# Transformer block: modulated norms, gated mixers, Strassen-style squared-ReLU feed-forward, final RMS norm

A Trainium2 kernel in Tile, and a series of changes to it. Each change is traced through the code, then its result is given.

The kernel records the engine instructions as ops of a `Program`, with their output and input views, and `schedule` replays the ops in a modelled order into the tile layer, which places the semaphores. Activations live in fixed ranges of SBUF slots that rings hand out by name, and PSUM banks are handed out by `bank`; `Mem` and `Region` record which op reads or writes which bytes. The large matmuls split each operand into a high and a low part and add three products in PSUM. The mixers run over two halves of the tokens, then `feed_forward` runs three blocks of two token groups, with seven-product block multiplication except in the down product of the last block's last slab pair, which is `plain`. For each group, `square` collects the squares of the eight accumulators, `rms_row` turns their sum into a row factor, and `final` multiplies by that factor and by `nrm` and stores `yT`.

## The inputs

The reference program's inputs, by name, type and shape:

~~~text
x_prompt: float32 [1, 2048, 1024]
x_sample: float32 [1, 32, 1024]
c_prompt: float32 [1, 1024]
c_sample: float32 [1, 1024]
state_conv: float32 [1, 1, 3, 1536]
state_delta: float32 [1, 1, 4, 128, 128]
ada_w: float32 [1, 1024, 6144]
ada_b: float32 [1, 6144]
norm_mix_g: float32 [1, 1024]
norm_ffn_g: float32 [1, 1024]
w_in: float32 [1, 1024, 3080]
sgu_norm_g: float32 [1, 512]
sgu_w: float32 [1, 4, 128, 128]
sgu_b: float32 [1, 4, 128]
conv_w: float32 [1, 4, 1536]
dt_bias: float32 [1, 4]
a_log: float32 [1, 4]
dn_norm_g: float32 [1, 128]
w_out: float32 [1, 1024, 1024]
w_up: float32 [1, 1024, 4096]
w_down: float32 [1, 4096, 1024]
final_norm_g: float32 [1024]
~~~

## The kernel

This version passes the check below. Parts that the changes do not touch are left out, as marked.

~~~python
import heapq
import numpy as np
import concourse.bass as bass
import concourse.tile as tile
from concourse import mybir
F32 = mybir.dt.float32
F32R = mybir.dt.float32r
AF = mybir.ActivationFunctionType
ALU = mybir.AluOpType
ET = mybir.EngineType
PSUM = bass.MemoryType.PSUM
DRAM = bass.MemoryType.DRAM
P = 128
D = 1024
KT = 8
NP_ = 2048
NS = 32
T = NP_ + NS
H = 4
EPS = 1e-6
NEG = -1.0e30
GROUPS = [[(0, 512), (512, 512)], [(0, 400), (400, 400), (800, 256)]]
T0 = [0, 1024]
TW = [1024, 1056]
CHUNKS = [list(range(0, 8)), list(range(8, 17))]
WZ = 260
GB = [348, 348, 344]
FT = [0, 696, 1392]
G = 348
NB = 3
SETTLE = 6
SLABW = 8 * WZ
NC_ = 17
SLOT = 1056
HALF = 528
NSLOT = 28
PE, DVE, ACT, POOL, DMA, NONE = range(6)
TABLES = {AF.Silu: "silu", AF.Gelu_apprx_tanh: "gelu", AF.Exp: "exp", AF.Ln: "ln"}
DMA_LATENCY = 3500
LATENCY = {(PE, DVE): 230, (PE, ACT): 230, (PE, POOL): 230, (DVE, PE): 380, (DVE, DVE): 130, (DVE, ACT): 160,
           (DVE, POOL): 190, (DVE, DMA): 150, (ACT, PE): 370, (ACT, DVE): 175, (ACT, ACT): 180, (ACT, POOL): 210,
           (ACT, DMA): 150, (POOL, PE): 390, (POOL, DVE): 100, (POOL, ACT): 130, (POOL, POOL): 130, (POOL, DMA): 100}
PORT = 100
CHAIN, INV, LOCAL, EVAC, GEMM, IDLE = range(6)
ORDER = [list(range(10)), [0, 2, 3, 4, 5, 6, 7, 1, 8, 9]]
def segs(hf, g):
    o, w = GROUPS[hf][g]
    if hf == 1 and g == 2:
        return [(0, w - NS, 0), (w - NS, NS, 1)]
    return [(0, w, 0)]
class Mem:
    def __init__(self, n, p=P, whole=False):
        self.arr = np.empty((n, p), np.uint8)
        self.reads, self.writes = [], []
        self.all = Region(self.arr) if whole else None
    def view(self, lo, shape, real):
        n = int(np.prod(shape[1:]))
        a = self.arr[lo : lo + n].reshape(tuple(shape[1:]) + (self.arr.shape[1],))
        a = np.moveaxis(a, -1, 0)[: shape[0]]
        return View(self, a, a, real, ())
    def read(self, reg, i, preds):
        preds.update(j for r, j in self.writes if r.meets(reg))
        self.reads.append((reg, i))
# ... lines 64 to 75 left out
    def __init__(self, a):
        self.a = a
        self.lo = a.__array_interface__["data"][0]
        self.hi = self.lo + sum((n - 1) * s for n, s in zip(a.shape, a.strides)) + 1
        self.dense = self.hi - self.lo == a.size
    def covers(self, o):
        return self.dense and self.lo <= o.lo and o.hi <= self.hi
    def meets(self, o):
        if self.lo >= o.hi or o.lo >= self.hi:
            return False
        return (self.dense and o.dense) or np.shares_memory(self.a, o.a)
class View:
    def __init__(self, mem, reg, sh, real, steps):
        self.mem, self.reg, self.sh, self.real, self.steps = mem, reg, sh, real, steps
    @property
    def region(self):
        return self.mem.all or Region(self.reg)
    @property
    def whole(self):
        return self.mem.all is not None
    @property
    def shape(self):
        return self.sh.shape
    @property
    def n(self):
        return int(np.prod(self.sh.shape[1:]))
    def step(self, name, sh, reg, *a, **k):
        return View(self.mem, reg, sh, self.real, self.steps + ((name, a, k),))
    def __getitem__(self, ix):
        sh = self.sh[ix]
        return self.step("__getitem__", sh, sh if self.reg is self.sh else self.reg, ix)
# ... lines 107 to 129 left out
    def bc(self, shape):
        return self.step("broadcast_to", np.broadcast_to(np.uint8(0), shape), self.reg, list(shape))
    def pbc(self, n):
        return self.step("partition_broadcast", np.broadcast_to(np.uint8(0), (n,) + self.shape), self.reg, n)
    def f32(self):
        return self.step("bitcast", self.sh, self.reg, F32)
    @property
    def ap(self):
        x = self.real()
        for name, a, k in self.steps:
            x = getattr(x, name)(*a, **k)
        return x
def R(x):
    return x.ap if isinstance(x, View) else x
class Op:
    __slots__ = ("eng", "cost", "lat", "fn", "npred", "succ", "prio", "table", "port", "ready", "start")
    def __init__(self, eng, cost, lat, fn, prio, table):
        self.eng, self.cost, self.lat, self.fn, self.prio, self.table = eng, cost, lat, fn, prio, table
        self.npred, self.succ, self.ready, self.start = 0, [], 0.0, 0.0
class Program:
    def __init__(self):
        self.ops = []
        self.prio = EVAC
    def at(self, prio):
        prog = self
        class At:
            def __enter__(self):
                self.old, prog.prio = prog.prio, prio
            def __exit__(self, *a):
                prog.prio = self.old
        return At()
# ... lines 161 to 178 left out
    def schedule(self):
# ... lines 180 to 190 left out
        def release(i, t):
# ... lines 192 to 194 left out
            else:
                heapq.heappush(wait[o.eng], (t, i))
        def finish(i, start, end):
            o = ops[i]
            o.start = start
            order.append((start, i))
            for j in o.succ:
                s = ops[j]
                s.ready = max(s.ready, end + o.lat + LATENCY.get((o.eng, s.eng), 0.0))
                s.npred -= 1
                if s.npred == 0:
                    release(j, s.ready)
# ... lines 207 to 214 left out
        while True:
            best = None
            for e in range(5):
# ... lines 218 to 223 left out
                if wait[e]:
                    at, i = wait[e][0]
                    at = max(free[e], at, shared if ops[i].port else 0.0)
                    t = at if t is None else min(t, at)
# ... lines 228 to 231 left out
            t, e = best
            while wait[e] and wait[e][0][0] <= t:
                i = heapq.heappop(wait[e])[1]
                heapq.heappush(ready[e][ops[i].port], key[i])
# ... lines 236 to 257 left out
class Kern:
    def __init__(self, tc, i, o):
        self.tc, self.nc, self.i, self.o = tc, tc.nc, i, o
        self.p = Program()
    def act(self, out, in_, func, scale=None, bias=None, accum=None):
        nc = self.nc
        c = (52 if in_.whole else 94) + 0.833 * out.n
        kw = {}
        for name, v in (("scale", scale), ("bias", bias), ("accum_out", accum)):
            if v is not None:
                kw[name] = v
                c += 93 if isinstance(v, View) else 0
        self.p.op(ACT, c, lambda: nc.scalar.activation(out=R(out), in_=R(in_), func=func, **{k: R(v) for k, v in kw.items()}),
                  [out, accum], [in_, scale, bias], table=TABLES.get(func))
    def _e(self, eng):
        return self.nc.gpsimd if eng == POOL else self.nc.vector
    def tt(self, out, a, b, op, eng=DVE):
        n = out.n
        if eng == DVE:
            c = 68 + 1.042 * n
        elif op == ALU.pow:
            c = 300 + 165 * n
        else:
            c = 150 + (1.65 if op == ALU.mult and n < 300 else 2.1) * n
        e = self._e(eng)
        self.p.op(eng, c, lambda: e.tensor_tensor(out=R(out), in0=R(a), in1=R(b), op=op), [out], [a, b])
    def stt(self, out, a, s, b, op0, op1):
        nc = self.nc
        c = 68 + 1.042 * out.n + (62 if isinstance(s, View) else 0)
        self.p.op(DVE, c, lambda: nc.vector.scalar_tensor_tensor(out=R(out), in0=R(a), scalar=R(s), in1=R(b), op0=op0, op1=op1),
                  [out], [a, s, b])
    def ts(self, out, a, s1, op0, s2=None, op1=None, eng=DVE):
        kw = {} if op1 is None else {"op1": op1}
        c = 68 + (1.042 if a.whole else 0.521) * out.n + 62 * sum(isinstance(s, View) for s in (s1, s2))
        if eng == POOL:
            c = 150 + 1.5 * out.n
        e = self._e(eng)
        self.p.op(eng, c, lambda: e.tensor_scalar(out=R(out), in0=R(a), scalar1=R(s1), scalar2=R(s2), op0=op0, **kw),
                  [out], [a, s1, s2])
# ... lines 297 to 303 left out
    def fill(self, out, value, eng=POOL):
        e = self._e(eng)
        self.p.op(eng, 100 + out.n, lambda: e.memset(R(out), value), [out], [])
    def transpose32(self, out, in_):
        nc = self.nc
        self.p.op(DVE, 68 + 1.042 * out.n, lambda: nc.vector.transpose(R(out), R(in_)), [out], [in_])
    def dma(self, out, in_, n=None):
        nc = self.nc
        v = out if isinstance(out, View) else in_
        b = 4 * int(np.prod(v.shape)) if n is None else n
        x = b / 360
        self.p.op(DMA, max(500, x), lambda: nc.sync.dma_start(out=R(out), in_=R(in_)), [out], [in_], lat=DMA_LATENCY + min(0, x - 500))
    def mms(self, calls, cost):
        nc = self.nc
        def fn():
            for out, l, r, kw in calls:
                nc.tensor.matmul(R(out), R(l), R(r), **kw)
        shape = (calls[0][1].shape[0], calls[0][1].n)
        self.p.op(PE, cost, fn, [c[0] for c in calls], [x for c in calls for x in c[1:3]], table=shape)
    def mm(self, out, lhsT, rhs, cost=None, start=True, stop=True, **kw):
        c = cost or 9 + 4 * rhs.n / 2.4
        self.mms([(out, lhsT, rhs, dict(start=start, stop=stop, **kw))], c)
    def tr(self, out, in_, ident):
        nc = self.nc
        self.p.op(PE, 114, lambda: nc.tensor.transpose(R(out), R(in_), R(ident)), [out], [in_, ident])
    def mm3(self, ps, wh, wl, ah, al, first, last, **kw):
        self.mms([(ps, wh, ah, dict(start=first, stop=False, **kw)), (ps, wh, al, dict(start=False, stop=False, **kw)),
                  (ps, wl, ah, dict(start=False, stop=last, **kw))], 3 * (0.443 * ps.n + 5))
    def sbuf(self, name, shape, dtype=F32):
        t = self.per.tile(list(shape), dtype, name=name)
        return Mem(int(np.prod(shape[1:]))).view(0, shape, lambda: t)
    def dram(self, name, shape, dtype=F32):
        t = self.dr.tile(list(shape), dtype, name=name)
        return Mem(int(np.prod(shape[1:])), shape[0]).view(0, shape, lambda: t)
    def slot(self, s, lo, shape):
        n = int(np.prod(shape[1:]))
        assert lo + n <= SLOT, (s, lo, shape)
        box = self.slots[s]
        def real():
            x = box["t"][: shape[0], lo : lo + n]
            if len(shape) == 3:
                x = x.rearrange("p (a b) -> p a b", a=shape[1])
            if len(shape) == 4:
                x = x.rearrange("p (a b c) -> p a b c", a=shape[1], b=shape[2])
            return x
        return box["m"].view(lo, shape, real)
    def era(self, s, dtype):
        box = self.slots[s]
        def fn():
            box["t"] = self.slp.tile([P, SLOT], dtype, tag=f"s{s}", name=f"s{s}")
        self.p.op(NONE, 0.0, fn, [box["m"].view(0, (P, SLOT), None)], [])
    def bank(self, tag):
        ring = self.banks[tag]
        b = ring.pop(0)
        ring.append(b)
        cell = {}
        def fn():
            cell["t"] = self.psp.tile([P, 512], F32, tag=f"b{b}", name=f"{tag}{b}")
        v = self.bmem[b].view(0, (P, 512), lambda: cell["t"])
        self.p.op(NONE, 0.0, fn, [v], [])
        return v
    def ring(self, tag, places, shape):
        self.rings[tag] = [(s, lo) for s, lo in places]
        self.rshape[tag] = shape
    def new(self, tag, shape=None):
        r = self.rings[tag]
        s, lo = r.pop(0)
        r.append((s, lo))
        return self.slot(s, lo, shape or self.rshape[tag])
    def half(self, tag, w=512):
        return self.new(tag, (P, w))
    def slab(self, src, n):
# ... lines 376 to 378 left out
        def fn():
            cell["h"] = self.slabs.tile([P, SLABW], F32R, tag=f"wh{k}", name="wh")
            cell["l"] = self.slabs.tile([P, SLABW], F32R, tag=f"wl{k}", name="wl")
# ... lines 382 to 403 left out
    def next_slab(self):
        cur = self.sn
        self.sn = self.slab(*self.sq.pop(0)) if self.sq else None
        return cur
    def run(self):
        tc, nc = self.tc, self.nc
        engines = {ET.PE, ET.DVE, ET.Activation, ET.Pool, ET.SP}
        with (
            tc.tile_pool(name="per", bufs=1) as self.per,
            tc.tile_pool(name="slabs", bufs=1, reuse_waits="tile") as self.slabs,
            tc.tile_pool(name="slots", bufs=1, reuse_waits="tile") as self.slp,
            tc.tile_pool(name="dram", bufs=1, space=DRAM) as self.dr,
            tc.tile_pool(name="ps", bufs=1, space=PSUM) as self.psp,
# ... lines 417 to 424 left out
    def setup(self):
# ... lines 426 to 477 left out
        self.mask = sl(14, 512, (P, P))
        for n, ring in enumerate(("sml", "smc", "smv")):
            rg(ring, [(14, 640 + 48 * n + 16 * e) for e in range(3)], (P, 16))
        self.wsT = sl(15, 0, (P, H, P))
# ... lines 482 to 484 left out
        def small(name, shape, s=16):
            v = sl(s, pos[0], shape)
            pos[0] += v.n
            setattr(self, name, v)
# ... lines 489 to 527 left out
    def startup(self):
        i, c = self.i, self.dma
        c(self.craw, i["cT"])
        self.act(self.cs, self.craw, AF.Silu)
        self.fill(self.ones, 1.0, DVE)
        self.fill(self.mhalf, -0.5, DVE)
        xr = [[8, 9, 10, 11], [4, 5, 7, 12]]
# ... lines 535 to 537 left out
        def stats(g):
            acc = row[g]
            self.act(acc, x[g][0], AF.Square)
            for k in range(1, KT):
                sq = self.half("E")
                self.act(sq, x[g][k], AF.Square)
                self.tt(acc, acc, sq, ALU.add, DVE if g == 0 or k % 2 else POOL)
            self.rms_row([acc], 512, acc)
        load(0)
        k1 = self.slot(13, 512, (P, 248))
        c(k1, i["k1"])
        self.adab = k1[:, :96].re("p (j k q) -> p j k q", j=6, k=KT)
        self.cp(self.nrm, k1[:, 96:120].re("p (n k) -> p n k", n=3))
        self.cp(self.ident, k1[:, 120:248])
        stats(0)
# ... lines 553 to 572 left out
    def consts(self):
        i = self.i
        ld = lambda v, src: self.dma(v, src, 4 * int(np.prod(v.shape)))
        bc = lambda v, n: self.dma(v, i[n].partition_broadcast(P))
        with self.p.at(GEMM):
            ld(self.wsT, i["wsT"])
            self.fill(self.wsT[64:128, :, 0:64], 0.0)
# ... lines 580 to 604 left out
    def ada_first(self, f, ps):
        ws = []
        for e in range(2):
            w = self.new("ada")
            self.dma(w, self.i["ada0"][f, :, 1024 * e : 1024 * e + 1024])
            ws.append(w)
        for e in range(2):
            self.mms([(ps[32 * s : 32 * s + 2, :256], self.cs[:, 4 * e + s, :], ws[e][:, 256 * s : 256 * s + 256],
                       dict(start=(e == 0), stop=(e == 1), tile_position=(0, 32 * s), skip_group_check=True))
                      for s in range(4)], 480)
        ar = self.arow[:, 256 * (f % 2) : 256 * (f % 2) + 256]
        self.act(ar, ps[:, :256], AF.Copy)
        for e in range(2):
            self.tr(ps[:, 256 + 128 * e : 384 + 128 * e], ar[:, 128 * e : 128 * e + 128], self.ident)
        m = self.modc[:, 0:2, f]
        for s in range(4):
            part = ps[:, 256:512].re("p (e s r) -> p e s r", e=2, s=4)[:, :, s, 0:2]
            self.tt(m, part, self.adab[:, 0:2, f] if s == 0 else m, ALU.add)
        self.ts(self.a1[:, f], m[:, 1], 1.0, ALU.add, self.nrm[:, 0, f : f + 1], ALU.mult)
    def ada(self, j, tag, bank):
        ps = self.bank(bank)
        self.fill(ps, 0.0, DVE)
        for k2 in range(0, KT, 2):
            calls = []
            for k in (k2, k2 + 1):
                ws = []
                for e in range(2):
                    w = self.new(tag)
                    self.dma(w, self.i["adaw"][j - 1, k, :, 1024 * e : 1024 * e + 1024])
                    ws.append(w)
                calls += [(ps[32 * s : 32 * s + 2, :], self.cs[:, k, :], ws[s // 2][:, 512 * (s % 2) : 512 * (s % 2) + 512],
                           dict(start=(k == 0), stop=(k == KT - 1), tile_position=(0, 32 * s), skip_group_check=True))
                          for s in range(4)]
            self.mms(calls, 1750)
        self.act(self.arow, ps, AF.Copy)
        pt = self.bank(bank)
        for b in range(4):
            self.tr(pt[:, 128 * b : 128 * b + 128], self.arow[:, 128 * b : 128 * b + 128], self.ident)
        sel = pt.re("p (b s r) -> p b s r", b=4, s=4)[:, :, :, 0:2]
        v = lambda t: t[:, 2 * j : 2 * j + 2].re("p e (f b) q -> p b (e f) q", f=2)
        for b in range(4):
            self.tt(v(self.modc)[:, b], sel[:, b], v(self.adab)[:, b], ALU.add)
    def scale_col(self, out, kind, n):
        for q in range(2):
            self.stt(out[:, :, q], self.modc[:, kind, :, q], 1.0, self.nrm[:, n, :], ALU.add, ALU.mult)
    def rms_row(self, acc, w, out):
        ps = self.bank("M")
        pieces = [min(e, w - P) for e in range(0, w, P)]
        n = len(pieces)
        calls = []
        for c, e in enumerate(pieces):
            for b, a in enumerate(acc):
                calls.append((ps[:, c : c + 1], a[:, e : e + P], self.ones[:, 0:1],
                              dict(start=(b == 0), stop=(b == len(acc) - 1))))
        self.mms(calls, 230 * len(calls))
        r = self.rcol[0]
        self.rcol.append(self.rcol.pop(0))
        self.ts(r[:, :n], ps[:, :n], 1.0 / D, ALU.mult, EPS, ALU.add)
        self.tt(r[:, :n], r[:, :n], self.mhalf[:, :n], ALU.pow, POOL)
        pr = self.bank("M")
        for c, e in enumerate(pieces):
            self.tr(pr[:, e : e + P], r[:, c : c + 1].bc((P, P)), self.ident)
        if out is None:
            return pr[:, :w]
        self.act(out, pr[:, :w], AF.Copy)
        return out
    def rsqrt_small(self, r, m):
        p, n = m.shape
        self.tt(r, m, self.mhalf[:p, :n], ALU.pow, POOL)
    def x_src(self, hf):
        return lambda k, o, w: self.i["xT"][k, :, T0[hf] + o : T0[hf] + o + w]
    def x_stats(self, hf):
        for g, (o, w) in enumerate(GROUPS[hf]):
            acc = self.xacc[:, :w]
            for k in range(KT):
                x = self.half("E", w)
                self.dma(x, self.x_src(hf)(k, o, w))
                if k == 0:
                    self.act(acc, x, AF.Square)
                else:
                    self.act(x, x, AF.Square)
                    self.tt(acc, acc, x, ALU.add, POOL)
            self.rms_row([acc], w, acc)
            for k in range(KT):
                x = self.half("E", w)
                self.dma(x, self.x_src(hf)(k, o, w))
                self.h_value(hf, g, k, x, acc, self.a1, 0)
                self.dma(self.h1_d[k][:, o : o + w], x)
    def h_tile(self, hf, g, k, x, r, a, kind):
        o, w = GROUPS[hf][g]
        bh, bl = self.BH[k][:, o : o + w], self.BL[k][:, o : o + w]
        self.h_value(hf, g, k, x, r, a, kind)
        self.split(bh, bl, x)
    def split(self, bh, bl, x, eng=DVE):
        self.act(bh, x, AF.Copy)
        self.tt(bl, x, bh.f32(), ALU.subtract, eng)
    def h_value(self, hf, g, k, x, r, a, kind):
        self.tt(x, x, r, ALU.mult, POOL if k % 3 == 2 else DVE)
        for so, sw, q in segs(hf, g):
            s = slice(so, so + sw)
            c, b = a[:, k, q : q + 1], self.modc[:, kind, k, q : q + 1]
            if k % 4 == 1 and not kind:
                self.ts(x[:, s], x[:, s], c, ALU.mult, b, ALU.add, POOL)
            elif kind or k % 4 == 3:
                self.act(x[:, s], x[:, s], AF.Identity, scale=c, bias=b)
            else:
                self.ts(x[:, s], x[:, s], c, ALU.mult, b, ALU.add)
# ... lines 712 to 724 left out
    def mixers(self):
        for hf in range(2):
            self.v_stage(hf)
            with self.p.at(CHAIN):
                self.gates(hf)
            fm = ["k0", "q0", "v0", "k1", "q1", "v1", "k2", "q2", "v2", "k3", "q3", "v3"]
            have, due = 0, []
            for s in ORDER[hf][:8]:
                wh, wl = self.next_slab()
                if hf == 0 and s == 2:
                    self.x_stats(1)
                for m in range(2):
                    if s < 2:
                        for g in range(1 - hf, len(GROUPS[hf])):
                            self.z_out(hf, g, 2 * s + m, self.gemm(hf, g, wh, wl, m))
                        have += 1
                    else:
                        name = fm[2 * (s - 2) + m]
                        self.qkv_tile(hf, name, wh, wl, m)
                        if name[0] == "v":
                            self.delta(hf, int(name[1]))
                            due.append(int(name[1]))
                    while due and due[0] < have:
                        with self.p.at(CHAIN):
                            self.delta_chain(hf, due.pop(0))
            self.u_stage(hf)
            if hf == 0:
                for g in range(len(GROUPS[1])):
                    self.load_group(1, g, self.h1_d)
        for q in range(2):
            self.dma(self.o["conv"][q], self.cvo[:, q])
        for hf in range(2):
            for g in range(len(GROUPS[hf])):
                self.load_group(hf, g, self.mix_d[hf])
            if hf == 0:
# ... lines 760 to 763 left out
    def chunk(self, c):
        return (c * P, P) if c < 16 else (NP_, NS)
    def tok_mm(self, ps, c, hf, wh, wl, n):
# ... lines 767 to 770 left out
        for k in range(KT):
            hh, hl = self.BH[k][:, t0 : t0 + w], self.BL[k][:, t0 : t0 + w]
            out = ps[:w, :n]
            self.mms([(out, hh, wv[:, k], dict(start=(k == 0), stop=False)), (out, hl, wv[:, k], dict(start=False, stop=False)),
                      (out, hh, lv[:, k], dict(start=False, stop=(k == KT - 1)))], 3 * (0.443 * n + 5))
    def gemm_k(self, ps, wh, wl, m, hf, g, k):
        o, w = GROUPS[hf][g]
        n = slice(256 * k + 128 * m, 256 * k + 128 * m + 128)
        with self.p.at(GEMM):
            self.mm3(ps, wh[:, n], wl[:, n], self.BH[k][:, o : o + w], self.BL[k][:, o : o + w], k == 0, k == KT - 1)
    def gemm(self, hf, g, wh, wl, m):
# ... lines 782 to 785 left out
    def v_stage(self, hf):
# ... lines 787 to 793 left out
        cs = CHUNKS[hf]
        for part, chunks in enumerate((cs[:4], cs[4:])):
            va = [self.v_tile(hf, c, 0, *first) for c in chunks]
            if part == 1:
# ... lines 798 to 800 left out
    def v_tile(self, hf, c, s, wh, wl):
        _, w = self.chunk(c)
        ps = self.bank("g")
        with self.p.at(GEMM):
            self.tok_mm(ps, c, hf, wh, wl, WZ)
        self.cp(self.ab[:w, s, c, :], ps[:w, 256:260])
# ... lines 807 to 810 left out
    def gate_tile(self, c, vg):
# ... lines 812 to 817 left out
        for e in range(2):
            self.stt(vg[e][:w], vg[e][:w], r, self.sgug[:w, 256 * e : 256 * e + 256], ALU.mult, ALU.mult)
            if c == 16:
                self.dma(self.o["sv"][:, 256 * e : 256 * e + 256], vg[e][:w])
        pt = self.bank("M")
        with self.p.at(LOCAL):
            for g in range(H):
                self.mm(pt[:, g * w : g * w + w], vg[g // 2][:w, 128 * (g % 2) : 128 * (g % 2) + 128], self.wsT[:w, g, :w])
# ... lines 826 to 830 left out
    def gates(self, hf):
        cs = slice(CHUNKS[hf][0], CHUNKS[hf][-1] + 1)
        n = len(CHUNKS[hf])
        tm = lambda: self.new("gt")[:, :, :n]
        b = self.ab[:, 0, cs].re("p c h -> p h c")
        a = self.ab[:, 1, cs].re("p c h -> p h c")
        e = tm()
        self.act(e, b, AF.Exp, scale=-1.0)
        self.ts(e, e, 1.0, ALU.add)
        nc = self.nc
# ... lines 841 to 910 left out
    def batches(self, hf):
        return [(b, [2 * b, 2 * b + 1]) for b in (range(0, 4) if hf == 0 else range(4, 8))] + ([(8, [16])] if hf else [])
# ... lines 913 to 918 left out
    def delta_local(self, hf, h, nb):
# ... lines 920 to 933 left out
        for b, cl in self.batches(hf):
            n = len(cl)
            t0, w = self.chunk(cl[0])
            W = n * w
# ... lines 938 to 985 left out
    def load_chunks(self, kq, src, t0, W):
        self.dma(kq[:, :, :W], src[:, :, t0 : t0 + W])
        if W == NS:
            self.dma(kq[:, :, W:P], src[:, :, t0 + W - P : t0])
    def pk_parts(self, n, w):
        if n == 2:
            return [(slice(0, P), slice(0, 3), slice(0, 256))]
        return [(slice(0, w), slice(0, 1), slice(0, w)), (slice(0, w), slice(1, 3), slice(0, P))]
    def delta_inv(self, hf, h, nb):
# ... lines 995 to 997 left out
        M = nb[:, :1024].re("p (c i) -> p c i", c=8)
# ... lines 999 to 1082 left out
    def delta_chain(self, hf, h):
        c0 = CHUNKS[hf][0]
        nch = len(CHUNKS[hf])
        S = self.S[h]
        bat = self.batches(hf)
        def load(b, cl):
            n = len(cl)
            t0, w = self.chunk(cl[0])
            W = n * w
# ... lines 1092 to 1101 left out
        for bi in range(len(bat)):
# ... lines 1103 to 1105 left out
            if n == 1:
                self.dma(self.o["dp"][h], S)
                S = self.Ss
# ... lines 1109 to 1141 left out
    def delta_out(self, hf, h, cl, of, so, f, t1):
        n = len(cl)
        t0, w = self.chunk(cl[0])
        W = n * w
# ... lines 1146 to 1197 left out
    def ffn_places(self):
        rg = self.ring
        e = [(s, G * e) for s in (25, 26, 27, 22, 23, 21, 3) for e in range(3)]
        for tag, n in (("fe", 6), ("fs", 2), ("fx", 1), ("fp", 1), ("fu", 2), ("fv", 1), ("fr", 3), ("fk", 4)):
            rg(tag, e[:n], (P, G))
            e = e[n:]
        self.spare = e
    def piece(self, tag, b):
        return self.new(tag, (P, GB[b]))
    def fsegs(self, b, g):
        w = GB[b]
        return [(0, w - NS, 0), (w - NS, NS, 1)] if (b, g) == (NB - 1, 1) else [(0, w, 0)]
    def span(self, b, g):
        t0 = FT[b] + GB[b] * g
        return slice(t0, t0 + GB[b])
    def h2_values(self, b):
        r = [self.piece("fs", b) for _ in range(2)]
        for g in range(2):
            self.dma(r[g], self.r2_d[:, self.span(b, g)])
        for k in range(4):
            h = []
            for kk in (k, k + 4):
                for g in range(2):
                    x = self.piece("fe", b)
                    self.dma(x, self.x2_d[kk][:, self.span(b, g)])
                    self.tt(x, x, r[g], ALU.mult, POOL if g else DVE)
                    for so, sw, q in self.fsegs(b, g):
                        ss = slice(so, so + sw)
                        self.act(x[:, ss], x[:, ss], AF.Identity, scale=self.a2[:, kk, q : q + 1], bias=self.modc[:, 3, kk, q : q + 1])
                    h.append(x)
            b11, b12, b21, b22 = h
            put = lambda i, x: self.dma(self.th_d[b % 2][i][:, k, : GB[b]], x)
            put(0, b11)
            t1 = self.piece("fe", b)
            self.tt(t1, b12, b11, ALU.subtract)
            put(2, t1)
# ... lines 1234 to 1236 left out
            put(5, b22)
            t2 = self.piece("fe", b)
            self.tt(t2, b22, t1, ALU.subtract)
            put(1, t2)
            self.tt(t1, b21, t2, ALU.subtract)
            put(6, t1)
    def h2_load(self, b):
        w = slice(0, GB[b])
        for i in range(7):
            for k in range(4):
                x = self.piece("fe", b)
                self.dma(x, self.th_d[b % 2][i][:, k, w])
                hi, lo = self.hp[i][k]
                self.split(hi[:, w], lo[:, w], x, POOL if b > 1 and k % 2 else DVE)
    def turn(self, ring):
        x = ring.pop(0)
        ring.append(x)
        return x
    def raw(self, ring, src):
        x = self.turn(ring)
        self.dma(x, src)
        return x
# ... lines 1259 to 1271 left out
    def up_weights(self, b, s):
# ... lines 1273 to 1283 left out
        self.tt(a21, a11, a21, ALU.subtract, POOL)
        out.append(self.operand(wr, a21, su[2]))
        self.tt(s2, a12, s2, ALU.subtract, POOL)
        out.append(self.operand(wr, s2, su[3]))
        return out + [self.operand(wr, a12), self.operand(wr, a22)]
    def down_weights(self, b, u):
# ... lines 1290 to 1308 left out
        yield self.operand(wr, a12, sd[3])
    def plain(self, b, q):
        return (b, q) == (NB - 1, 7)
    def feed_forward(self):
        sl = self.slot
        cell = {}
        def fn():
            for k in range(2):
                cell[k] = [self.slabs.tile([P, SLABW], F32R, tag=f"w{x}{k}", name=f"w{x}") for x in "hl"]
# ... lines 1318 to 1332 left out
        two = lambda s: [sl(s, 512 * e, (P, 512)) for e in range(2)]
        self.wr.append(tuple(two(5)))
        self.raws = two(0) + two(1) + two(8) + [self.raw1[0][:, 512 * e : 512 * e + 512] for e in range(2)]
        a = [sl(s, G * e, (P, G)) for s in (12, 13, 14, 15, 16) for e in range(3)] + [sl(*self.spare[0], (P, G))]
        self.acc = [a[2 * m : 2 * m + 2] for m in range(KT)]
        self.fbanks = list(range(8))
        self.h2_load(0)
        def up(b, s, ops):
            self.ffn_up(b, s, self.up_weights(b, s), ops)
            if s == 8 and b < NB - 1:
                self.h2_values(b + 1)
            if s == 15 and b < NB - 1:
                self.h2_load(b + 1)
        for b in range(NB):
            ops = {}
            for e in range(2):
                up(b, e, ops)
            for q in range(8):
                if q == SETTLE:
                    self.settle(b)
                then = {}
                for u, _ in enumerate(self.ffn_last(b, q, ops) if self.plain(b, q) else self.ffn_down(b, q, ops)):
                    if q < 7:
                        up(b, 2 * q + 2 + u, then)
                ops = then
    def take(self, w):
        b = self.fbanks.pop(0)
        self.banks["f"] = [b]
        return b, self.bank("f")[:, :w]
    def give(self, *banks):
        self.fbanks += [b for b, _ in banks]
    def ffn_up(self, b, s, w, ops):
        e = s % 2
        width = slice(0, GB[b])
        take = lambda: self.take(GB[b])
        def product(n, i, ps, start):
            for k in range(4):
                c = slice(128 * k, 128 * k + 128)
                hi, lo = self.hp[i][k]
                with self.p.at(GEMM):
                    self.mm3(ps[1], w[n][0][:, c], w[n][1][:, c], hi[:, width], lo[:, width], start and k == 0, k == 3, skip_group_check=True)
        def place(m, g):
            return self.piece("fr", b) if e else self.keep[g][m]
        def finish(m, g, t, src=None):
            self.act(t, t if src is None else src, AF.Relu)
            self.act(t, t, AF.Square)
            self.hidden(b, s, m, g, t, ops)
        if s % 2 == 0:
            self.keep = [[self.piece("fk", b) for _ in range(2)] for _ in range(2)]
        else:
            for m in range(2):
                k0, k1 = self.keep[0][m], self.keep[1][m]
                if self.plain(b, s // 2):
                    for g in range(2):
                        self.put(ops, (0, g), m, self.keep[g][m])
                    continue
                self.put(ops, "B11", m, k0)
                self.tt(k0, k1, k0, ALU.subtract)
                self.put(ops, "T1", m, k0)
        W = take()
        product(0, 0, W, True)
        p1 = self.piece("fp", b)
        self.act(p1, W[1], AF.Copy)
        Z = take()
        product(1, 1, Z, True)
        u2 = self.piece("fu", b)
        self.tt(u2, Z[1], p1, ALU.add)
        self.give(Z)
        X = take()
        product(2, 2, X, True)
        v5 = self.piece("fv", b)
        self.tt(v5, X[1], u2, ALU.add)
        Y = take()
        product(3, 3, Y, True)
        t = place(1, 1)
        self.tt(t, Y[1], v5, ALU.add)
        finish(1, 1, t)
        product(4, 5, X, False)
        t = place(0, 1)
        self.tt(t, X[1], u2, ALU.add)
        finish(0, 1, t)
        self.give(X)
# ... lines 1415 to 1422 left out
    def put(self, ops, name, m, x):
        ops.setdefault(name, {})[m] = self.operand(self.rp, x)
    def hidden(self, b, s, m, g, t, ops):
        put = lambda name, x: self.put(ops, name, m, x)
        if s % 2 == 0:
            return
        if self.plain(b, s // 2):
            return put((1, g), t)
        k0, k1 = self.keep[0][m], self.keep[1][m]
# ... lines 1432 to 1441 left out
    def settle(self, b):
        for m in range(KT):
            for g in range(2):
                a, x = self.acc[m][g], self.piece("fe", b)
                self.dma(x, self.x2_d[m][:, self.span(b, g)])
                for so, sw, q in self.fsegs(b, g):
                    ss = slice(so, so + sw)
                    self.stt(a[:, ss], a[:, ss], self.modc[:, 5, m, q : q + 1], x[:, ss], ALU.mult, ALU.add)
    def add(self, b, q, m, g, ps, first=False, last=False):
        a = self.acc[m][g]
        if q == 0 and first:
            self.act(a[:, : GB[b]], ps, AF.Copy)
        elif q < SETTLE:
            self.tt(a[:, : GB[b]], ps, a[:, : GB[b]], ALU.add)
        else:
            for so, sw, c in self.fsegs(b, g):
                ss = slice(so, so + sw)
                self.stt(a[:, ss], ps[:, ss], self.modc[:, 5, m, c : c + 1], a[:, ss], ALU.mult, ALU.add)
        if q == 7 and last:
            self.square(b, m, g)
    def ffn_down(self, b, q, ops):
        w = [self.down_weights(b, 2 * q + u) for u in range(2)]
        pair = lambda: [self.take(GB[b]) for _ in range(2)]
        def product(name, ps, start, wu):
            wh, wl = next(wu)
            for j in range(2):
                for k in range(2):
                    c = slice(256 * k + 128 * j, 256 * k + 128 * j + 128)
                    with self.p.at(GEMM):
                        self.mm3(ps[j][1], wh[:, c], wl[:, c], *ops[name][k], start and k == 0, k == 1, skip_group_check=True)
        def add(ps, ms, g, first=False, last=False):
            for j, m in enumerate(ms):
                self.add(b, q, m, g, ps[j][1], first, last)
        for u in range(2):
# ... lines 1476 to 1493 left out
            self.give(*B2)
            product("B22", B1, False, w[u])
            add(B1, lo, 1, first=True, last=True)
            self.give(*B1)
            if q == 7 and u == 1:
                for g in range(2):
                    self.final(b, g, self.ssq[g][1:])
            yield
    def ffn_last(self, b, q, ops):
        w = {}
        for g, u in ((0, 0), (0, 1), (1, 0), (1, 1)):
            if u not in w:
                w[u] = [self.operand(self.wr, self.raw(self.raws, self.i["w_d"][2 * q + u, x])) for x in range(4)]
            for i in range(2):
                for j in range(2):
                    m = 4 * i + 2 * u + j
                    ps = self.take(GB[b])
                    for e in range(2):
                        wh, wl = w[u][2 * i + e]
                        for k in range(2):
                            c = slice(256 * k + 128 * j, 256 * k + 128 * j + 128)
                            with self.p.at(GEMM):
                                self.mm3(ps[1], wh[:, c], wl[:, c], *ops[(e, g)][k], e == k == 0, e == k == 1)
                    self.add(b, q, m, g, ps[1], last=True)
                    self.give(ps)
            if u == 1:
                self.final(b, g, self.ssq[g][1:])
        yield
    def square(self, b, m, g):
        end = (b, g) == (NB - 1, 1)
        a = self.acc[m][g][:, : GB[b]]
        if self.ssq[g] is None or self.ssq[g][0] != b:
            sa = self.piece("fs", b)
            self.ssq[g] = [b, sa]
            self.act(sa, a, AF.Square)
            return
        x = self.piece("fp" if end and m == 7 else "fx", b)
        self.act(x, a, AF.Square)
        sa = self.ssq[g][1]
        if end and m in (6, 7):
            self.ssq[g].append(x)
        else:
            self.tt(sa, sa, x, ALU.add, DVE if end else POOL)
    def final(self, b, g, sq):
        w, ts = GB[b], self.span(b, g)
        end = (b, g) == (NB - 1, 1)
        r = self.rms_row(sq, w, None if end else sq[0])
        for m in range(KT):
            a, n = self.acc[m][g][:, :w], self.nrm[:, 2, m : m + 1]
            with self.p.at(GEMM):
                if end:
                    if m % 2 == 0:
                        y = self.slot((25, 26, 22, 23)[m // 2], 0, (P, 2, w))
                    self.stt(y[:, m % 2], a, n, r, ALU.mult, ALU.mult)
                    if m % 2:
                        self.dma(self.o["yT"][m - 1 : m + 1, :, ts].rearrange("m p t -> p m t"), y)
                    continue
                if m % 2 == 0 and (b < NB - 1 or m < 6):
                    self.tt(a, a, r, ALU.mult, POOL)
                    self.act(a, a, AF.Copy, scale=n)
                else:
                    self.stt(a, a, n, r, ALU.mult, ALU.mult)
                with self.p.at(LOCAL):
                    self.dma(self.o["yT"][m, :, ts], a)
def layout(x_prompt, x_sample, c_prompt, c_sample, state_conv, state_delta, ada_w, ada_b, norm_mix_g, norm_ffn_g,
           w_in, sgu_norm_g, sgu_w, sgu_b, conv_w, dt_bias, a_log, dn_norm_g, w_out, w_up, w_down, final_norm_g):
    ac = np.ascontiguousarray
    a = {}
    a["xT"] = np.concatenate([x_prompt[0], x_sample[0]], 0).T.reshape(KT, P, T)
    a["cT"] = np.stack([c_prompt[0], c_sample[0]], -1).reshape(KT, P, 2).transpose(1, 0, 2)
    a["ada0"] = ada_w[0][:, :2048].reshape(KT, P, 2, KT, P).transpose(3, 1, 0, 2, 4).reshape(KT, P, 2048)
    a["adaw"] = ada_w[0][:, 2048:].reshape(KT, P, 2, 2048).transpose(2, 0, 1, 3)
    col = lambda v: v.reshape(-1, P).T
    norms = [col(g) for g in (norm_mix_g[0], norm_ffn_g[0], final_norm_g)]
    a["k1"] = np.concatenate([np.repeat(col(ada_b[0]), 2, 1)] + norms + [np.eye(P, dtype=np.float32)], 1)
    w = w_in[0]
    u, v, q, k, vv, z, ab = (w[:, s:e] for s, e in (
        (0, 512), (512, 1024), (1024, 1536), (1536, 2048), (2048, 2560), (2560, 3072), (3072, 3080)))
    lay = lambda m: m.reshape(KT, P, -1).transpose(1, 0, 2).reshape(P, -1)
    a["w_v"] = np.stack([lay(np.concatenate([v[:, 256 * s : 256 * s + 256], ab[:, 4 * s : 4 * s + 4]], 1)) for s in range(2)])
    hd = lambda m, h: m[:, 128 * h : 128 * h + 128]
    cols = [hd(z, h) for h in range(H)] + [hd(m, h) for h in range(H) for m in (k, q, vv)] + [hd(u, g) for g in range(4)]
    a["w_b"] = np.stack([lay(np.concatenate(cols[2 * s : 2 * s + 2], 1)) for s in range(10)])
    a["w_o"] = np.stack([lay(w_out[0][:, 256 * s : 256 * s + 256]) for s in range(4)])
    a["w_u"] = w_up[0].reshape(2, 4, P, 16, 2, P).transpose(3, 4, 0, 2, 1, 5).reshape(16, 4, P, 512)
    a["w_d"] = w_down[0].reshape(8, 2, 2, P, 2, 2, 2, P).transpose(0, 5, 4, 1, 3, 2, 6, 7).reshape(16, 4, P, 512)
    a["convw"] = conv_w[0].reshape(4, 12, P).transpose(2, 1, 0)
    a["sconv"] = state_conv[0, 0].reshape(3, 12, P).transpose(2, 1, 0)
    a["wsT"] = sgu_w[0].transpose(2, 0, 1)
    a["sgub"] = sgu_b[0].reshape(-1)
    a["sgug"] = sgu_norm_g[0]
    a["dngc"] = dn_norm_g[0].reshape(P, 1)
    a["dtb"] = dt_bias[0]
    a["alog"] = a_log[0]
    a["s0"] = state_delta[0, 0]
    a["triu"] = np.triu(np.ones((P, P), np.float32))
    a["mask"] = np.where(np.triu(np.ones((P, P), bool)), 0.0, NEG).astype(np.float32)
    a["eye16"] = np.eye(16, dtype=np.float32).reshape(-1)
    return {n: ac(t) for n, t in a.items()}
OUTS = {"yT": (KT, P, T), "conv": (2, P, 12, 3), "dp": (H, P, P), "ds": (H, P, P), "sv": (NS, 512)}
def unlayout(r):
    ac = np.ascontiguousarray
    y = r["yT"].reshape(D, T).T
    cv = [ac(r["conv"][q].transpose(2, 1, 0).reshape(1, 1, 3, 1536)) for q in range(2)]
    return (ac(y[:NP_])[None], ac(y[NP_:])[None], cv[0], r["dp"][None, None], cv[1], r["ds"][None, None], r["sv"][None, None])
def body(tc, **aps):
    ins = {n: a for n, a in aps.items() if n not in OUTS}
    Kern(tc, ins, {n: aps[n] for n in OUTS}).run()
def kernel(**inputs):
# ... lines 1603 to 1606 left out
    aps = {n: nc.dram_tensor(n, a.shape, mybir.dt.from_np(a.dtype), kind="ExternalInput").ap() for n, a in arrays.items()}
    aps.update({n: nc.dram_tensor(n, s, F32, kind="ExternalOutput").ap() for n, s in OUTS.items()})
    with tile.TileContext(nc) as tc:
        body(tc, **aps)
    r = run_bass_kernel_spmd(nc, [arrays], core_ids=[0])
    return unlayout({n: np.asarray(r.results[0][n]) for n in OUTS})
~~~

## The check

Each version is built for the chip and then run in the instruction-level simulator with its race detector on. The run must end, and the outputs must be finite and agree with the reference within bounds. A version can fail by a data race (a PSUM bank conflict among them), a semaphore race, a deadlock, NaN or inf, wrong values, a read of memory that it has not written, or a refusal by the build. The simulator fills memory that was never written with NaN and refuses most reads of bytes that still belong to an earlier tile. Tile gives a tile its slot at its first write; tiles of one tag take their slots in the order in which the code first writes them, while other ready work may be reordered; a deadlock over slots is found when the kernel is built.

## Change 1, to the kernel above

~~~diff
--- before.py
+++ after.py
@@ -651,12 +651,10 @@
         ps = self.bank("M")
         pieces = [min(e, w - P) for e in range(0, w, P)]
         n = len(pieces)
-        calls = []
-        for c, e in enumerate(pieces):
-            for b, a in enumerate(acc):
-                calls.append((ps[:, c : c + 1], a[:, e : e + P], self.ones[:, 0:1],
-                              dict(start=(b == 0), stop=(b == len(acc) - 1))))
-        self.mms(calls, 230 * len(calls))
+        for b, a in enumerate(acc):
+            self.mms([(ps[:, c : c + 1], a[:, e : e + P], self.ones[:, 0:1],
+                       dict(start=(b == c == 0), stop=(b == len(acc) - 1 and c == n - 1), skip_group_check=len(acc) > 1))
+                      for c, e in enumerate(pieces)], 230 * n)
         r = self.rcol[0]
         self.rcol.append(self.rcol.pop(0))
         self.ts(r[:, :n], ps[:, :n], 1.0 / D, ALU.mult, EPS, ALU.add)
~~~

In `rms_row`, the matmuls into `ps` are issued as one op per tile of `acc`, with `start` on the first matmul only and `stop` on the last only. Two things are to be checked: whether each column of `ps` after the first is overwritten, not added to stale data, by its first matmul, and whether the ops of successive `acc` tiles reach `ps` in the order traced.

`bank` makes `ps` one `[P, 512]` F32 tile, 2 KiB per partition, which is one PSUM bank. Each stationary operand `a[:, e : e + P]` has 128 columns, so each matmul writes one column on all 128 partitions. The only `start` falls at `b == c == 0`. The Trainium skill's PSUM page says that this clears the written-bits of the whole bank in every quadrant written, here all four. Columns 1 and up are distinct, so their first matmuls find clear bits and overwrite.

Among the calls shown, only the last span passes several tiles: `sa` and the squares of `m` 6 and 7, giving three ops of three matmuls. `mms` declares `[c[0] for c in calls]` as outputs, so the three ops name the same columns. An edge between outputs is what `bank` itself rests on: its op names only `[v]`, and matmuls that name that view only as output need `cell["t"]` set first. The Trainium skill's TensorE page has matmuls complete in program order. The second and third tiles therefore find set bits and add.

Verdict: it passes the check.

Result: the version passed the check.

## Change 2, to the kernel above

~~~diff
--- before.py
+++ after.py
@@ -1372,6 +1372,8 @@
                 with self.p.at(GEMM):
                     self.mm3(ps[1], w[n][0][:, c], w[n][1][:, c], hi[:, width], lo[:, width], start and k == 0, k == 3, skip_group_check=True)
         def place(m, g):
+            if self.plain(b, s // 2):
+                return self.piece("fk", b)
             return self.piece("fr", b) if e else self.keep[g][m]
         def finish(m, g, t, src=None):
             self.act(t, t if src is None else src, AF.Relu)
~~~

In `ffn_up`, `place` now takes a new piece of the `fk` ring for every result of a `plain` slab, instead of `self.keep[g][m]` or a piece of `fr`. Two things are to be checked: whether `self.keep[g][m]` still names the tile holding the even slab's result for that `m` and `g`, and whether the odd slab's `fk` pieces are written only after `put` has read the kept tiles.

The ring `fk` has 4 places, and `new` pops the front one and appends it at the back. `plain` holds for `b` 2 with `s` 14 and 15. At `s` 14 the line building `self.keep` takes all four; call them K0 to K3, so `self.keep[0][0]` is K0, `[0][1]` K1, `[1][0]` K2 and `[1][1]` K3. The front is K0 again. `t = place(1, 1)` then takes K0, and `place(0, 1)` takes K1, where `self.keep[g][m]` would name K3 and K2. `finish` works in those tiles, and `hidden` returns at once for an even `s`.

At `s` 15 the four calls `self.put(ops, (0, g), m, self.keep[g][m])` are traced ahead of the first `take()`, so the odd slab's pieces come after them. What they fetch is already misplaced: the operand of group 0, `m` 0 comes from K0, which holds group 1, `m` 1, and group 1, `m` 0 comes from K2 while its result lies in K1. `ffn_last` multiplies these operands into the accumulators of tokens 1392 to 2079, whose outputs are wrong.

Verdict: it gives wrong values.

Result: the version gave wrong values.

~~~text
output 0 (1, 2048, 1024): relative error 1.809e-01 (under 2e-2 is asked for); farthest at (0, 1593, 420): -3.2860796451568604 for 6.523079872131348
output 1 (1, 32, 1024): relative error 3.220e-01 (under 2e-2 is asked for); farthest at (0, 11, 969): 9.335824012756348 for -0.4321092665195465
output 2 (1, 1, 3, 1536): relative error 6.294e-07 (under 2e-2 is asked for); farthest at (0, 0, 1, 1056): -3.4620227813720703 for -3.462026834487915
output 3 (1, 1, 4, 128, 128): relative error 2.999e-06 (under 2e-2 is asked for); farthest at (0, 0, 3, 38, 67): 0.4544057548046112 for 0.4543991684913635
output 4 (1, 1, 3, 1536): relative error 5.896e-07 (under 2e-2 is asked for); farthest at (0, 0, 2, 240): -1.6069859266281128 for -1.6069823503494263
[cut]
~~~

## Change 3, to the kernel above

~~~diff
--- before.py
+++ after.py
@@ -1530,6 +1530,8 @@
         x = self.piece("fp" if end and m == 7 else "fx", b)
         self.act(x, a, AF.Square)
         sa = self.ssq[g][1]
+        if end and m in (1, 3, 5):
+            self.act(a, a, AF.Copy, scale=self.nrm[:, 2, m : m + 1])
         if end and m in (6, 7):
             self.ssq[g].append(x)
         else:
~~~

In `square`, for the last span, the accumulators of `m` 1, 3 and 5 are multiplied in place by their column of `nrm` after they are squared. Two things are to be checked: whether the square in `x` is taken from the unscaled `a`, and whether each of these rows of `yT` carries the `nrm` factor exactly once after `final`.

In `square`, `self.act(x, a, AF.Square)` is traced first and names `a` as its input. The new `self.act(a, a, AF.Copy, scale=self.nrm[:, 2, m : m + 1])` comes after it and names `a` as its output. `Mem.read` records that read, so the later write to the same bytes follows it. The square in `x` is therefore that of the unscaled accumulator, and the row factor `r` built from it is right.

`ffn_last` reaches `square` once per `m` for group 1, with `m` 0 first, so 1, 3 and 5 all pass the new lines and hold `a * nrm`. `final` is unchanged: for `end` every row runs `self.stt(y[:, m % 2], a, n, r, ALU.mult, ALU.mult)` with `n = self.nrm[:, 2, m : m + 1]`. Rows 1, 3 and 5 become `a * nrm * nrm * r`, while the other five carry `nrm` once. The span starts at 1392 + 344 = 1736 and ends at 2079, so 384 features of those tokens, all sample tokens included, are wrong.

Verdict: it gives wrong values.

Result: the version gave wrong values.

~~~text
output 0 (1, 2048, 1024): relative error 4.118e-01 (under 2e-2 is asked for); farthest at (0, 1966, 404): -65.09072875976562 for -22.426790237426758
output 1 (1, 32, 1024): relative error 1.031e+00 (under 2e-2 is asked for); farthest at (0, 3, 490): -74.82717895507812 for -27.30781364440918
output 2 (1, 1, 3, 1536): relative error 5.482e-07 (under 2e-2 is asked for); farthest at (0, 0, 0, 965): 1.4520015716552734 for 1.4519987106323242
output 3 (1, 1, 4, 128, 128): relative error 2.920e-06 (under 2e-2 is asked for); farthest at (0, 0, 3, 38, 67): 0.4544057548046112 for 0.45439958572387695
output 4 (1, 1, 3, 1536): relative error 5.896e-07 (under 2e-2 is asked for); farthest at (0, 0, 2, 240): -1.6069859266281128 for -1.6069823503494263
[cut]
~~~

## Change 4, on top of change 1

~~~diff
--- before.py
+++ after.py
@@ -1528,6 +1528,8 @@
         x = self.piece("fp" if end and m == 7 else "fx", b)
         self.act(x, a, AF.Square)
         sa = self.ssq[g][1]
+        if end and m in (1, 3, 5):
+            self.act(a, a, AF.Copy, scale=self.nrm[:, 2, m : m + 1])
         if end and m in (6, 7):
             self.ssq[g].append(x)
         else:
@@ -1536,13 +1538,20 @@
         w, ts = GB[b], self.span(b, g)
         end = (b, g) == (NB - 1, 1)
         r = self.rms_row(sq, w, None if end else sq[0])
+        if end:
+            rs = self.piece("fs", b)
+            with self.p.at(GEMM):
+                self.act(rs, r, AF.Copy)
         for m in range(KT):
             a, n = self.acc[m][g][:, :w], self.nrm[:, 2, m : m + 1]
             with self.p.at(GEMM):
                 if end:
                     if m % 2 == 0:
                         y = self.slot((25, 26, 22, 23)[m // 2], 0, (P, 2, w))
-                    self.stt(y[:, m % 2], a, n, r, ALU.mult, ALU.mult)
+                    if m % 2 and m < 6:
+                        self.tt(y[:, 1], a, rs, ALU.mult, POOL)
+                    else:
+                        self.stt(y[:, m % 2], a, n, r, ALU.mult, ALU.mult)
                     if m % 2:
                         self.dma(self.o["yT"][m - 1 : m + 1, :, ts].rearrange("m p t -> p m t"), y)
                     continue
~~~

For the last span, `square` scales accumulators 1, 3 and 5 by `nrm`, and `final` copies `r` into `rs` and multiplies those rows by it on `POOL`. Two things are to be checked: whether the `fs` piece given to `rs` holds nothing still to be read when it is written, and whether every row of `yT` receives `nrm` and the root-mean-square factor exactly once.

The ring `fs` has two places, both in slot 27. In block 2 `h2_values` is not called, since `up` asks for `b < NB - 1`, so the requests run: `sa` of group 0, `sa` of group 1, then `rs`. `rs` thus gets group 0's place. There `rms_row` had left group 0's `r`, read by eight rows of the earlier `final`, three on `POOL` and five through `stt`. All are traced before this `final` and name that `r` as input, so the write to `rs` follows them. Group 1's `sa` sits in the other place, and `y` uses slots 25, 26, 22 and 23.

For `m` 1, 3 and 5, `square` scales `a` by `nrm` after taking its square, and `final` runs `self.tt(y[:, 1], a, rs, ALU.mult, POOL)`, which applies the row factor alone. For `m` 0, 2, 4, 6 and 7 the accumulator is unscaled and `stt` multiplies by `n` and `r`. Each of the eight rows gets both factors once, and each store is traced after both halves of its `y`.

Verdict: it passes the check.

Result: the version passed the check.

## Change 5, on top of change 4

~~~diff
--- before.py
+++ after.py
@@ -651,10 +651,12 @@
         ps = self.bank("M")
         pieces = [min(e, w - P) for e in range(0, w, P)]
         n = len(pieces)
-        for b, a in enumerate(acc):
-            self.mms([(ps[:, c : c + 1], a[:, e : e + P], self.ones[:, 0:1],
-                       dict(start=(b == c == 0), stop=(b == len(acc) - 1 and c == n - 1), skip_group_check=len(acc) > 1))
-                      for c, e in enumerate(pieces)], 230 * n)
+        calls = []
+        for c, e in enumerate(pieces):
+            for b, a in enumerate(acc):
+                calls.append((ps[:, c : c + 1], a[:, e : e + P], self.ones[:, 0:1],
+                              dict(start=(b == 0), stop=(b == len(acc) - 1))))
+        self.mms(calls, 230 * len(calls))
         r = self.rcol[0]
         self.rcol.append(self.rcol.pop(0))
         self.ts(r[:, :n], ps[:, :n], 1.0 / D, ALU.mult, EPS, ALU.add)
~~~

In `rms_row`, the matmuls return to a single op that runs column by column over all `acc` tiles, with `start` and `stop` set for each column. Two things are to be checked: whether each column's sum is complete before the next column's `start` clears bits in the bank of `ps`, and whether `final` writes `rs` only after any reader of that `fs` piece has finished.

The list `calls` is filled with `c` outside and `b` inside, and one op issues it in that order. For the last span `acc` has three tiles and `pieces` is 0, 128, 216, so the nine matmuls go column 0 three times, then column 1, then column 2. Matmuls complete in program order, so a column has its third product before the next column's `start=(b == 0)`. The Trainium skill's PSUM page says that this `start` clears written-bits in the bank and leaves the data. No later matmul returns to an earlier column, so the finished sums stay for `self.ts(r[:, :n], ps[:, :n], ...)`.

`fs` has two places, and block 2 asks for three pieces in succession: `sa` for group 0, `sa` for group 1, `rs`. The third is group 0's place, which `rms_row` had filled with group 0's `r` through `out`. Its readers are the `tt` and `stt` calls of the earlier `final`. They are traced first with `r` among their inputs, which `Mem.read` appends to `self.reads`, so the copy into `rs` comes behind them. The matmuls above read the other place as `sq[0]`.

Verdict: it passes the check.

Result: the version passed the check.

## Change 6, on top of change 4

~~~diff
--- before.py
+++ after.py
@@ -1528,8 +1528,6 @@
         x = self.piece("fp" if end and m == 7 else "fx", b)
         self.act(x, a, AF.Square)
         sa = self.ssq[g][1]
-        if end and m in (1, 3, 5):
-            self.act(a, a, AF.Copy, scale=self.nrm[:, 2, m : m + 1])
         if end and m in (6, 7):
             self.ssq[g].append(x)
         else:
~~~

In `square`, the in-place multiplication of accumulators 1, 3 and 5 by `nrm` is removed, while `final` keeps its `POOL` multiplication of those rows by `rs`. Two things are to be checked: whether `rs` is an SBUF tile holding the whole of `r` before `POOL` reads it, and whether rows 1, 3 and 5 of the last span of `yT` receive the `nrm` factor exactly once.

`piece` goes through `slot`, whose tiles come from `self.slp`, a pool with no `space` argument and so in SBUF; `rs` is `(P, 344)` there. For `end`, `rms_row` returns `pr[:, :w]`, and its transposes at 0, 128 and 216 fill columns 0 to 343. `self.act(rs, r, AF.Copy)` copies all 344, and `self.tt(y[:, 1], a, rs, ALU.mult, POOL)` names `rs` as an input, so it waits for the copy. `POOL` reads no PSUM, and `rs` is complete.

After the removal, `square` only reads `a`, so accumulators 1, 3 and 5 reach `final` unscaled. There the test `m % 2 and m < 6` is true for exactly these three, and the `tt` multiplies `a` by `rs`; `n` is not among its operands. `rs` carries only the root-mean-square factor, because `rms_row` uses no `nrm`. The other five rows go through `stt` with `n` and `r`. Rows 1, 3 and 5 thus carry `nrm` zero times, and their 384 features are wrong for tokens 1736 to 2079, the sample tokens among them.

Verdict: it gives wrong values.

Result: the version gave wrong values.

~~~text
output 0 (1, 2048, 1024): relative error 1.463e-01 (under 2e-2 is asked for); farthest at (0, 1966, 404): -7.727087497711182 for -22.426790237426758
output 1 (1, 32, 1024): relative error 3.663e-01 (under 2e-2 is asked for); farthest at (0, 3, 490): -9.96588134765625 for -27.30781364440918
output 2 (1, 1, 3, 1536): relative error 5.482e-07 (under 2e-2 is asked for); farthest at (0, 0, 0, 965): 1.4520015716552734 for 1.4519987106323242
output 3 (1, 1, 4, 128, 128): relative error 2.920e-06 (under 2e-2 is asked for); farthest at (0, 0, 3, 38, 67): 0.4544057548046112 for 0.45439958572387695
output 4 (1, 1, 3, 1536): relative error 5.896e-07 (under 2e-2 is asked for); farthest at (0, 0, 2, 240): -1.6069859266281128 for -1.6069823503494263
[cut]
~~~
